# A change to a kernel

A Trainium2 kernel in raw Bass. Each change is traced through the code before it is run; then its result is given, and at the end why.

## The inputs

From the reference program:

~~~python
D_MODEL = 2048
BATCH = 1
SEQ = 512
DEPTH = 1
SB_HEADS = 8
SB_HEAD_DIM = 128
SB_WIDTH = SB_HEADS * SB_HEAD_DIM
SB_BLOCK = 128
HG_HEADS = 8
HG_KEY_DIM = 128
HG_VAL_DIM = 128
HG_K_WIDTH = HG_HEADS * HG_KEY_DIM
HG_V_WIDTH = HG_HEADS * HG_VAL_DIM
HG_CHUNK = 64
IN_COLS = 3 * SB_WIDTH + 2 * HG_K_WIDTH + 2 * HG_V_WIDTH + 2 * D_MODEL
D_FF = 5632
CONV_WIDTH = 3
EPS = 1e-6
kernel_name = "hybrid_stickbreaking_hgrn2_convffn"
_drawn_inputs = setup_inputs
def setup_inputs(seed: int = 0) -> dict:
    key = jax.random.key(seed)
    ks = jax.random.split(key, 16)
    f32 = jnp.float32
    nrm = lambda k, shape, s: jax.random.normal(k, shape, f32) * s
    return {
        "x": nrm(ks[0], (BATCH, SEQ, D_MODEL), 1.0),
        "g_mix": 1.0 + nrm(ks[1], (DEPTH, D_MODEL), 0.02),
        "w_in": nrm(ks[2], (DEPTH, D_MODEL, IN_COLS), D_MODEL ** -0.5),
        "g_q": 1.0 + nrm(ks[3], (DEPTH, SB_HEAD_DIM), 0.02),
        "g_k": 1.0 + nrm(ks[4], (DEPTH, SB_HEAD_DIM), 0.02),
        "lb_logits": nrm(ks[5], (DEPTH + 1, HG_K_WIDTH), 0.5),
        "g_hg_out": 1.0 + nrm(ks[6], (DEPTH, HG_VAL_DIM), 0.02),
        "p_a": nrm(ks[7], (DEPTH, SB_WIDTH, D_MODEL), SB_WIDTH ** -0.5),
        "p_b": nrm(ks[8], (DEPTH, HG_V_WIDTH, D_MODEL), HG_V_WIDTH ** -0.5),
        "w_o": nrm(ks[9], (DEPTH, D_MODEL, D_MODEL), D_MODEL ** -0.5),
        "g_ffn": 1.0 + nrm(ks[10], (DEPTH, D_MODEL), 0.02),
        "w_up": nrm(ks[11], (DEPTH, D_MODEL, 2 * D_FF), D_MODEL ** -0.5),
        "conv_w": nrm(ks[12], (DEPTH, CONV_WIDTH, 2 * D_FF), CONV_WIDTH ** -0.5),
        "conv_b": nrm(ks[13], (DEPTH, 2 * D_FF), 0.02),
        "w_down": nrm(ks[14], (DEPTH, D_FF, D_MODEL), D_FF ** -0.5),
    }
def setup_inputs(seed=0):
    import zlib
    import numpy as np
    out = dict(_drawn_inputs(seed))
    spreads = {}
    factors = {'g_mix': 4.102,
     'g_q': 28.393,
     'g_k': 26.674,
     'lb_logits': 2.908,
     'g_hg_out': 8.0,
     'g_ffn': 13.263,
     'conv_b': 13.085}
    for name, (base, spread) in spreads.items():
        noise = np.random.default_rng([zlib.crc32(name.encode()), seed]).standard_normal(out[name].shape)
        drawn = base * np.exp(spread * noise) if base else spread * noise
        out[name] = __import__('jax').numpy.asarray(drawn.astype(out[name].dtype))
    for name, factor in factors.items():
        out[name] = (out[name] * factor).astype(out[name].dtype)
    return out
~~~

## The kernel

This version passes the check below. Parts that the changes do not touch are left out, as marked.

~~~python
import numpy as np
import concourse.bass as bass
from concourse import mybir
F32 = mybir.dt.float32
F32R = mybir.dt.float32r
I32 = mybir.dt.int32
ALU = mybir.AluOpType
ACT = mybir.ActivationFunctionType
P = 128
SEQ = 512
DM = 2048
KT = DM // P
# ... lines 13 to 17 left out
MASKED = -(2.0 ** 100)
UK = 8
UC = UK * P
WSLOTS = 4
LEAD = 2
NB = SEQ // P
SUB = [2, 8, 32]
VC4 = 192
STAGE4 = SEQ + NB * VC4
HEAD_UNITS = 14
HEAD_TILES = 7
HEADS_PER_BODY = 2
BODY1 = HEADS_PER_BODY * HEAD_UNITS
UNITS1 = HEADS * HEAD_UNITS
UNITS2 = 2 * KT
UNITS3 = 2 * KT
GROUP = 4
GATES = 2 * KT
GATE_TILES = 8
GATE_PAIRS = (GATES - GATE_TILES) // 2
PAIR_SLOTS = GATE_PAIRS * (KT // 2)
START_G = UNITS1
START_P = START_G + 2 * GATE_TILES
START2 = START_P + PAIR_SLOTS
RAWS, PLACES = 3, 3
FOURTH = 11
START3 = START2 + UNITS2
START4 = START3 + UNITS3
HALF = SEQ // 2
KP = KT // 2
CYCLE = KP + GROUP
RING = 6
SC = 4 * P
WC = 7 * P
GROUPS_F = [[0, 1]] + [list(range(4 * g + 2, 4 * g + 6)) for g in range(10)] + [[FT - 2, FT - 1]]
STAGES, END_STAGES, END = 2, 8, 168
LAST = 2
XS = [(0, 1), (1, 2), (2, 3), (3, 4)] + [(k, k + 2) for k in range(4, KT, 2)]
WARM, HALVED = 14, 3
ROUNDED = 2
def feed_forward_slots():
    def whole(c, g):
        nonlocal d
        d += 1
        return (c, d - 1, GROUPS_F[g], True, True)
    slots, d = [], 0
    for f in range(FT):
        slots += [("up", f, kp) for kp in range(KP)]
        if 2 <= f < 6:
            slots += [("down", [whole(c, 0), whole(c + 1, 0)]) for c in range(4 * (f - 2), 4 * (f - 1), 2)]
        elif f >= 6:
            slots += [("down", [whole(c, (f - 2) // 4)]) for c in range((f - 2) % 4 * 4, (f - 2) % 4 * 4 + 4)]
    def pair(c):
        nonlocal d
        d += 2
        return [("down", [(c, d - 2, GROUPS_F[10], True, False)]),
                ("down", [(c, d - 2, GROUPS_F[11], False, True), (c + 1, d - 1, GROUPS_F[11], True, False)]),
                ("down", [(c + 1, d - 1, GROUPS_F[10], False, True)])]
    slots += pair(8)
    slots += [("down", [whole(c, 11), whole(c + 1, 11)]) for c in range(0, 8, 2)]
    return slots + pair(10) + pair(12) + pair(14)
TABLE = feed_forward_slots()
SLOTS = len(TABLE)
NPRE, NGATE, BATCH = 24, PAIR_SLOTS // 2, 12
LANES = 3
UPS = [sum(t[0] == "up" for t in TABLE[NPRE:n]) for n in range(SLOTS + 1)]
START_F = [TABLE.index(("up", f, 0)) for f in range(FT)]
assert [t[1] for t in TABLE[:NPRE]] == [f for f in range(3) for _ in range(KP)] and NPRE % RING == 0
assert SLOTS == 528
DOWNS = sorted((d, c) for t in TABLE if t[0] == "down" for c, d, _, _, last in t[1] if last)
assert END == min(part[1] for t in TABLE[START_F[-1] + CYCLE:] for part in t[1])
assert [d for d, c in DOWNS] == list(range((len(GROUPS_F) - 1) * KT + 8))
S4, A12, A22, A11, S1, S3, S2 = range(7)
B21, B22, B11, T1, T3, T2, T4 = range(7)
PRODUCTS = [(A11, B11, 0, 0), (S2, T2, 0, 1), (A12, B21, 1, 0), (S4, B22, 1, 1),
            (A22, T4, 2, 0), (S1, T1, 2, 1), (S3, T3, 3, 0)]
DVE_STEPS4 = 7
WIDE = 7
WIDE_PRODUCTS = [(A11, B11), (S2, T2), (S3, T3), (A22, T4), (S1, T1), (A12, B21), (S4, B22)]
EARLY = 3
# ... lines 98 to 103 stand in the diff
ROW = [0, 512, 896, 1152, 1280]
P_MIX, P_FFN, P_CONV = 0, KT, 2 * KT
P_LB0 = P_CONV + 2 * FT * 4
P_LB1 = P_LB0 + HEADS
P_GQ = P_LB1 + HEADS
P_GK, P_GH = P_GQ + 1, P_GQ + 2
NPAR = P_GQ + 3
EXP_LN_SET, SIGMOID_SET = 6, 2
SUMSQ = [{2: "q", 4: "k", 21: "out"}, {6: "q", 7: "k", 21: "out"}]
T_UNITS = [5, 6, 8, 10, 11, 12, 14]
def raw_place(j):
    return j % RAWS if j < FOURTH else (3, 2, 0, 1)[(j - FOURTH) % 4]
def raw_loads(j):
    return sum(raw_place(i) == raw_place(j) for i in range(j + 1))
class Steps:
    def __init__(self, eng, sem):
        self.eng, self.sem, self.base, self.n = eng, sem, 0, 0
    def did(self, ins):
        ins.then_inc(self.sem, 1)
        self.n += 1
    def wait(self, back=0):
        self.eng.wait_ge(self.sem, self.base + (self.n - back))
def build_program(nc, x_t, wstream, wgates, wslots, wfirst, params, out_t):
    gates_dram = nc.dram_tensor("gates_scratch", (KT, 2, P, SEQ), F32, kind="Internal").ap()
    sums_dram = nc.dram_tensor("sums_scratch", (NGATE + NPRE, P, WC), F32, kind="Internal").ap()
    base = (nc.sbuf_base + 63) // 64 * 64
    T = SEQ * 4
    def sb(name, cols, at, dt=F32):
        return nc.alloc_sbuf_tensor_at(name, [P, cols], dt, offset=base + at)
    w_raw = [sb(f"w_raw{j}", UC, 8 * UC * j) for j in range(WSLOTS)]
    w_lo = [sb(f"w_lo{j}", UC, 8 * UC * j, F32R) for j in range(WSLOTS)]
    w_hi = [sb(f"w_hi{j}", UC, 8 * UC * j + 4 * UC, F32R) for j in range(WSLOTS)]
    g_raw = [sb(f"g_raw{j}", WC, 4 * WC * j) for j in range(RAWS)]
    g_hi = [sb(f"g_hi{j}", WC, 4 * WC * (RAWS + 2 * j), F32R) for j in range(PLACES)]
    g_lo = [sb(f"g_lo{j}", WC, 4 * WC * (RAWS + 2 * j + 1), F32R) for j in range(PLACES)]
    assert 4 * WC * (RAWS + 2 * PLACES) <= 8 * WSLOTS * UC
    R1 = 12 * WSLOTS * UC
    R2 = R1 + 2 * KT * T
    R3 = R2 + KT * T
    R4 = R3 + KT * T
    u_both = sb("u_both", 2 * KT * SEQ, R1, F32R)
    u_hi, u_lo = u_both[:, 0:KT * SEQ], u_both[:, KT * SEQ:2 * KT * SEQ]
    m_hi = sb("m_hi", KT * SEQ, R1, F32R)
    m_raw = sb("m_raw", KT * SEQ, R1 + KT * T)
    m_lo = sb("m_lo", KT * SEQ, R1 + KT * T, F32R)
    x_in = sb("x_in", KT * SEQ, R2)
    y_raw = sb("y_raw", KT * SEQ, R2)
    y_lo = sb("y_lo", KT * SEQ, R2, F32R)
    x_sq = sb("x_sq", KT * SEQ, R3)
    y_hi = sb("y_hi", KT * SEQ, R3, F32R)
    NZ = ROW[4]
    za = sb("za", NZ, R3)
    SP = NZ + 3 * P
    OWN = [4 * P, 0, 10 * P, 9 * P]
    sp = sb("sp", SP, R3 + 4 * NZ)
    sp_lo = sb("sp_lo", SP, R3 + 4 * NZ, F32R)
    sp_hi = sb("sp_hi", SP, R3 + 4 * NZ + 4 * SP, F32R)
    assert 13 * P == SP and 4 * NZ + 8 * SP <= 12 * NZ + 4 * (SEQ + 2 * P)
    xl = sb("xl", len(SUB) * STAGE4, R3)
    assert len(SUB) * STAGE4 <= 3 * NZ
    at = R3 + 12 * NZ
    NP = SEQ + SEQ // 2
    prod, prod_lo = sb("prod", NP, 32 * 1024), sb("prod_lo", NP, 32 * 1024, F32R)
    prod_hi = sb("prod_hi", NP, 32 * 1024 + 4 * NP, F32R)
    qn_hi, qn_lo = sb("qn_hi", SEQ, 32 * 1024, F32R), sb("qn_lo", SEQ, 32 * 1024 + T, F32R)
    kn_hi, kn_lo = (sb(n, 2 * P, 32 * 1024 + 2 * T + j * 8 * P, F32R) for j, n in enumerate(("kn_hi", "kn_lo")))
    assert 2 * T + 16 * P <= 8 * NP
    S = sb("S", NB * SEQ, at)
    cq = sb("cq", 6 * P, at + NB * T)
    kc = sb("kc", SEQ, at + NB * T + 4 * 6 * P)
    pre = sb("pre", SEQ, at + NB * T + 4 * 6 * P + T)
    suf = sb("suf", SEQ, at + NB * T + 4 * 6 * P + 2 * T)
    assert at + NB * T + 4 * 6 * P + 3 * T <= R4
    tile = [R4 + j * T for j in range(12)]
    qn, kn, v_in, v_tok = (sb(n, SEQ, tile[j]) for j, n in enumerate(("qn", "kn", "v_in", "v_tok")))
    sq, ms, rs, tmp, r_tok, og = (sb(n, SEQ, tile[4 + j]) for j, n in
                                  enumerate(("sq", "ms", "rs", "tmp", "r_tok", "og")))
    TOP = ROW[2]
    S_hi, S_lo = sb("S_hi", TOP, 40 * 1024, F32R), sb("S_lo", TOP, 40 * 1024 + 4 * TOP, F32R)
    v_hi2, v_lo2 = sb("v_hi2", 2 * P, 40 * 1024 + 8 * TOP, F32R), sb("v_lo2", 2 * P, tile[3], F32R)
# ... lines 184 to 260 left out
    tile_out = sem("tile_out")
# ... lines 262 to 284 left out
    gw_step, gw_sums, gate_step = sem("gw_step"), sem("gw_sums"), sem("gate_step")
# ... lines 286 to 310 left out
    def cols(t, j, n=SEQ):
        return t[:, bass.ds(j * n, n)] if not isinstance(j, int) else t[:, j * n:(j + 1) * n]
    def col(t, j):
        return t[:, bass.ds(j, 1)] if not isinstance(j, int) else t[:, j:j + 1]
# ... lines 315 to 341 left out
    def own_blocks(t):
        a = t[:, 4 * P:4 * P + 1]
        first = bass.AP(tensor=a.tensor, offset=a.offset, ap=[list(a.ap[0]), [3 * P, 2], [1, 2 * P]])
        return (first, 2 * P), (blocks_at(t, 0, 3 * P, NB), P), (blocks_at(t, 10 * P, 2 * P, 2), P)
# ... lines 346 to 393 left out
    with nc.Block() as block:
        @block.sync
        def _(sp_):
            def load_unit(n, slot):
                sp_.dma_start(w_raw[slot][:, :], wstream[n, :, :]
                              if isinstance(n, int) else wstream[bass.ds(n, 1), :, :]
                              .rearrange("o p c -> (o p) c")).then_inc(w_in_slot[slot], 16)
            def load_slot(n, ring):
                sp_.dma_start(w4_raw[ring][:, 0:SC], wslots[n, :, :]
                              if isinstance(n, int) else wslots[bass.ds(n, 1), :, :]
# ... lines 404 to 430 left out
            for j in range(PAIR_SLOTS):
# ... lines 432 to 443 left out
            for slot in range(WSLOTS):
                if slot == 0:
                    sp_.wait_ge(w_ready, START2 - 1)
                else:
                    sp_.wait_ge(w_ready, START2)
                    sp_.wait_ge(unit_done, START2 + slot + 1)
                load_unit(START_P + slot, slot)
            with sp_.Fori(START2 // WSLOTS + 1, START4 // WSLOTS) as r:
                for slot in range(WSLOTS):
                    sp_.wait_ge(unit_done, r * WSLOTS + (slot + 1))
                    load_unit(r * WSLOTS + (slot - PAIR_SLOTS), slot)
# ... lines 455 to 482 left out
        def _(pool):
# ... lines 484 to 535 left out
            def load_gates(c, j):
                src = gates_dram[c, :, :, :] if isinstance(c, int) else \
# ... lines 538 to 584 left out
        def _(act):
# ... lines 586 to 590 left out
            def split_ahead(start, i, body, p):
                q = p + LEAD
                before = PAIR_SLOTS if start >= START_P else 0
                if isinstance(i, int):
                    n = start + i * body + q
                    if WSLOTS + 1 < n < START4:
                        split_hi(n, n % WSLOTS, 16 * ((n - before) // WSLOTS + 1))
                else:
                    assert start % WSLOTS == 0 and body % WSLOTS == 0
                    split_hi(i * body + (start + q), q % WSLOTS,
                             i * (16 * body // WSLOTS) + 16 * ((start + q - before) // WSLOTS + 1))
# ... lines 602 to 725 left out
                if p == 16 + late:
                    act.wait_ge(lev_done, per(2, 2))
                    act.activation(S[:, P:SEQ], Z[2][:, 0:3 * P], ACT.Copy)
                    act.activation(S[:, SEQ + 2 * P:2 * SEQ], Z[3][:, 0:2 * P], ACT.Copy)
                    act.activation(S[:, 2 * SEQ + 3 * P:3 * SEQ], Z[3][:, 2 * P:3 * P],
                                   ACT.Copy).then_inc(cross_ready, 1)
                if p == 18 + late:
                    act.wait_ge(sel_ready, per(2, 2))
                    for b in range(2):
                        ins = act.activation(S_hi[:, ROW[b]:ROW[b + 1]], S[:, b * SEQ + b * P:(b + 1) * SEQ],
                                             ACT.Copy)
                    ins.then_inc(S_hi_ready, 1)
                if p == 19 + late:
                    act.wait_ge(mix_done, per(2, 2))
                    act.activation(cols(y_raw, per(1, HEADS)), misc_b[:, :], ACT.Copy)
                if p == 20:
                    squares_of(misc_b[:, :])
                if p == 21:
                    inv_sqrt_start(ms_ready, nth("out"), rs_ready)
            def phase1_body(i):
                for hh in range(HEADS_PER_BODY):
                    for p in range(HEAD_UNITS):
                        early = i == 0 and hh == 1
                        if not (early and p in (3, 5)):
                            split_ahead(0, i, BODY1, hh * HEAD_UNITS + p)
                        if early and p in (2, 4):
                            split_ahead(0, i, BODY1, hh * HEAD_UNITS + p + 1)
                        if not i == hh == 0:
                            head_steps(i, hh - 1, HEAD_UNITS + p)
                        head_steps(i, hh, p)
            for i in range(HEADS // HEADS_PER_BODY):
                phase1_body(i)
            def gate_hi(j):
                if j % 2 == 0:
                    act.wait_ge(g_raw_in[raw_place(j)], 16 * raw_loads(j))
                else:
                    act.wait_ge(gw_sums, j // 2 + 1)
                act.wait_ge(unit_done, WSLOTS + START_P + ((-1, 0, 0)[j] if j < PLACES else j - PLACES + 1))
                act.activation(g_hi[j % PLACES][:, :], g_raw[raw_place(j)][:, :], ACT.Copy).then_inc(w_hi_ready, 1)
            def gate_copy(k):
                act.wait_ge(gate_step, GATE_STEPS * k)
                for c, b in enumerate(gate_banks(k)):
                    if c < 6:
                        act.wait_ge(early_done, 6 * k + c + 1)
                    else:
                        act.wait_ge(unit_done, gate_unit(k))
                    act.activation(g_parts.rearrange("p (a x) -> p a x", a=2)[:, :, 2 * c * SEQ + HALF:2 * c * SEQ + SEQ],
                                   bank[b].rearrange("p (a c) -> p a c", a=2), ACT.Copy).then_inc(p1_ready, 1)
            def high_sums(kp):
                act.wait_ge(t_ready, kp + 1)
                act.activation(t_hi[kp][:, :], t_raw[:, :], ACT.Copy).then_inc(t_hi_ready, 1)
            YC = GROUP * SEQ
            def y_high(c):
                if c == 0:
                    steps.wait()
                if c == 2:
                    act.wait_ge(yb_ready, HEADS)
                act.wait_ge(unit_done, gate_unit(GATE_PAIRS - 2) + c + 1)
                act.activation(y_hi[:, c * YC:(c + 1) * YC], y_raw[:, c * YC:(c + 1) * YC],
                               ACT.Copy).then_inc(y_hi_ready, 1)
            for u in range(2 * GATE_TILES):
                if u + LEAD < 2 * GATE_TILES:
                    split_ahead(START_G, 0, 0, u)
                if u == 2 * GATE_TILES - 1:
                    gate_hi(0)
                if u == 0:
                    load_tables(EXP_LN_SET)
                head_steps(HEADS // HEADS_PER_BODY, -1, HEAD_UNITS + u)
                if u in T_UNITS:
                    high_sums(T_UNITS.index(u))
            for j in range(PAIR_SLOTS):
                if j == 0:
                    gate_hi(1)
                if j + 2 < PAIR_SLOTS:
                    gate_hi(j + 2)
                else:
                    if j + 2 == PAIR_SLOTS:
                        act.wait_ge(w_ready, START2)
                    split_ahead(START_P, 0, 0, j)
                if j % KP == KP - 1 and j // KP < WIDE_PAIRS:
# ... lines 806 to 813 stand in the diff
                    for p in range(2):
                        split_ahead(START2, i, 2 * 2, 2 * c + p)
                        if p == 0:
                            act.wait_ge(gate_in[c], i * 16 + 16)
                            act.activation(g_in[c][:, :], g_in[c][:, :], ACT.Sigmoid).then_inc(gate_sig, 1)
                        if p == 1:
                            act.wait_ge(m_raw_ready, i * 2 + (c + 1))
                            act.activation(cols(m_hi, i * 2 + c), cols(m_raw, i * 2 + c),
                                           ACT.Copy).then_inc(m_hi_ready, 1)
            def tile3(c):
                i = c // 2
                act.wait_ge(tile_out, 2 + TILES3 + c + 1)
                if c % 2 == 0 and i >= 3:
                    act.wait_ge(v_ready, i - 2)
                at_ = SEQ * (1 - c % 2)
                act.activation(v_raw[i % 3][:, at_:at_ + SEQ], hb[c % 2][:, :], ACT.Copy,
                               scale=col(par, P_FFN + c)).then_inc(v_raw_ready, 1)
                act.activation(sq[:, :], hb[c % 2][:, :], ACT.Square).then_inc(h_sq_ready, 1)
            def hi_kp(i):
                act.wait_ge(t_ready, KP + i + 1)
                act.activation(v_hi[i][:, 0:3 * HALF], v_raw[i % 3][:, 0:3 * HALF], ACT.Copy)
                act.activation(v_hi[i][:, 3 * HALF:VC], t_raw[:, :], ACT.Copy).then_inc(v_hi_ready, 1)
            def hi_slot(n):
                if exists(n):
                    at_, ring, loads = place(n)
                    if is_up(n) and not summed(n):
                        act.wait_ge(w4_sums, sums_before(n) + 1)
                    else:
                        act.wait_ge(w4_in[ring], loads * 16)
                    width = WC if is_up(n) else SC
                    act.activation(w4_hi[ring][:, 0:width], w4_raw[ring][:, 0:width], ACT.Copy).then_inc(w4_hi_ready, 1)
            for i in range(KP - 1):
                for p in range(4):
                    split_ahead(START3, i, 4, p)
                    if p == 0 and 0 < i < 6:
                        hi_kp(i - 1)
                    if p % 2 == 1:
                        tile3(2 * i + p // 2)
            split_ahead(START3, KP - 1, 4, 0)
            split_ahead(START3, KP - 1, 4, 1)
            act.wait_ge(unit_done, WSLOTS + START4 - 2)
            hi_kp(5)
            hi_slot(0)
            hi_kp(6)
            hi_slot(1)
            tile3(KT - 2)
            hi_slot(2)
            def p1_copy(n, f):
                act.wait_ge(slot_done, place(n)[0] - n_since(n, f))
                if f > 1:
                    act.wait_ge(first_out, 1)
                    act.wait_ge(up_out, (f - 1))
                elif f > 0:
                    act.wait_ge(up_out, 1)
                b0 = 4 * (f == 1)
                act.activation(g_sum[:, 0:HALF], bank[b0][:, 0:HALF], ACT.Copy).then_inc(p1_ready, 1)
            def low_halves(f, late):
                if late:
                    act.wait_ge(slot_done, START_F[f] + KP)
                    act.wait_ge(s_raw_ready, f)
                    act.activation(part_list(late_sum, 4), bank_halves(EARLY, 7, 1),
                                   ACT.Copy).then_inc(low_copied, 1)
                else:
                    act.wait_ge(early_done, 6 * WIDE_PAIRS + f - WIDE + 1)
                    act.wait_ge(up_out, f - 1)
                    act.activation(part_list(early_sum, EARLY), bank_halves(0, EARLY, 1),
                                   ACT.Copy).then_inc(low_copied, 1)
            def n_since(n, f):
                return n - (START_F[f] + KP)
            def conv_term(n, f, which):
                fn = f
                act.wait_ge(a_ready, fn * 2 + (which + 1))
                if f > 0:
                    act.wait_ge(s_raw_ready, fn)
                at_ = fn * 4 + (P_CONV + 4 * FT * which)
                act.activation((y_gate, y_val)[which][:, :], a_pad[which][:, PAD:PAD + SEQ], ACT.Identity,
                               scale=col(par, at_ + 2), bias=col(par, at_ + 3)).then_inc(conv_start, 1)
            def silu(n, f):
                act.wait_ge(conv_ready, (f + 1))
                act.activation(y_gate[:, :], y_gate[:, :], ACT.Silu).then_inc(silu_ready, 1)
# ... lines 894 to 988 left out
        def _(dve):
# ... lines 990 to 994 left out
            def split_ahead(start, i, body, p):
                q = p + LEAD
                if isinstance(i, int):
                    n = start + i * body + q
                    if WSLOTS + 1 < n < START4:
                        split_lo(n, n % WSLOTS)
                else:
                    split_lo(i * body + (start + q), q % WSLOTS)
# ... lines 1003 to 1326 left out
            def phase1_body(i):
                for hh in range(HEADS_PER_BODY):
                    for p in range(HEAD_UNITS):
# ... lines 1330 to 1337 left out
                        split_ahead(0, i, BODY1, hh * HEAD_UNITS + p)
# ... lines 1339 to 1371 left out
                dve.tensor_tensor(t_lo[kp][:, :], t_raw[:, :], t_hi[kp][:, :].bitcast(F32),
                                  ALU.subtract).then_inc(t_kp_ready, 1)
            def gate_sums(j):
                w, u = g_raw[raw_place(j)], j // 2
                dve.wait_ge(g_raw_in[raw_place(j)], 16 * raw_loads(j))
                dve.tensor_tensor(blocks(w, S1, 2).rearrange("p (a c) -> p a c", a=2),
                                  blocks(w, 0).unsqueeze(1).broadcast_to((P, 2, P)),
                                  blocks(w, A22, 2).rearrange("p (a c) -> p a c", a=2),
                                  ALU.add).then_inc(gw_step, 1)
                dve.wait_ge(gw_step, u * 2 + 1)
                dve.tensor_tensor(blocks(w, S2), blocks(w, S1), blocks(w, A11), ALU.add).then_inc(gw_step, 1)
                dve.wait_ge(gw_step, u * 2 + 2)
                dve.tensor_tensor(blocks(w, S4), blocks(w, A12), blocks(w, S2), ALU.add).then_inc(gw_sums, 1)
            def gate_lo(j):
                dve.wait_ge(w_hi_ready, START_P + j + 1)
                dve.tensor_tensor(g_lo[j % PLACES][:, :], g_raw[raw_place(j)][:, :],
                                  g_hi[j % PLACES][:, :].bitcast(F32), ALU.subtract).then_inc(w_ready, 1)
            def wide_early(k):
                dve.wait_ge(p1_ready, gate_copies(k) + EARLY)
                dve.tensor_tensor(gate_high(0, EARLY), gate_high(0, EARLY), gate_low(0, EARLY),
                                  ALU.add).then_inc(gate_step, 1)
            def wide_late(k):
                dve.wait_ge(p1_ready, gate_copies(k) + 7)
                dve.tensor_tensor(gate_high(EARLY, 7 - EARLY), gate_high(EARLY, 7 - EARLY), gate_low(EARLY, 7 - EARLY),
                                  ALU.add).then_inc(gate_step, 1)
            def wide_step(k):
                dve.wait_ge(gate_step, GATE_STEPS * k + 1)
                dve.tensor_tensor(gate_low(0), gate_high(1), gate_high(0), ALU.subtract).then_inc(gate_step, 1)
            def wide_pair(k, q):
                done, stores = GATE_STEPS * k, 16 * ((GATE_TILES + 2 * k) // 2)
                two = lambda t: t.rearrange("p (a c) -> p a c", a=2)
                if q == 1:
                    dve.wait_ge(gate_step, done + 3)
                    dve.tensor_tensor(gate_low(1), gate_low(0), gate_high(2), ALU.subtract).then_inc(gate_step, 1)
                    dve.scalar_tensor_tensor(out=gate_high(1), in0=gate_high(4), scalar=-1.0, in1=gate_low(0),
                                             op0=ALU.mult, op1=ALU.subtract).then_inc(gate_step, 1)
                    dve.wait_ge(gate_stored[1], stores)
                    dve.wait_ge(gate_step, done + 4)
                    dve.tensor_tensor(two(g_out[1][:, :]), gate_low(1).unsqueeze(1).broadcast_to((P, 2, HALF)),
                                      gate_high(3, 2), ALU.add).then_inc(gate_step, 1)
                if q == 2:
                    dve.wait_ge(gate_stored[0], stores)
                    dve.wait_ge(gate_step, done + 5)
                    dve.tensor_tensor(two(g_out[0][:, :]), gate_high(5, 2), gate_high(0, 2),
                                      ALU.add).then_inc(gate_step, 1)
                if q > 1:
                    dve.wait_ge(gate_step, done + (7, 6)[q - 2])
                    dve.tensor_tensor(g_out[q - 2][:, :], g_out[q - 2][:, :], r_tok[:, :],
                                      ALU.mult).then_inc(tile_out, 1)
            YC = GROUP * SEQ
            def y_low(c):
                dve.wait_ge(y_hi_ready, c + 1)
                dve.tensor_tensor(y_lo[:, c * YC:(c + 1) * YC], y_raw[:, c * YC:(c + 1) * YC],
                                  y_hi[:, c * YC:(c + 1) * YC].bitcast(F32), ALU.subtract).then_inc(y_ready, 1)
            for u in range(2 * GATE_TILES):
                if u in T_UNITS:
                    kp = T_UNITS.index(u)
                    u_whole(kp)
                    if kp > 0:
                        low_sums(kp - 1)
                    u_sums(kp)
                if u == T_UNITS[-1] + 1:
                    low_sums(KP - 2)
                if u + LEAD < 2 * GATE_TILES:
                    split_ahead(START_G, 0, 0, u)
                if u == 2 * GATE_TILES - 2:
                    gate_sums(1)
                if u == 2 * GATE_TILES - 1:
                    gate_lo(0)
                head_steps(HEADS // HEADS_PER_BODY, -1, HEAD_UNITS + u)
                if u > 0 and u % 2 == 0:
                    gate_tile(u // 2 - 1)
            for j in range(PAIR_SLOTS):
                if j == 0:
                    gate_lo(1)
                k, q = j // KP - 1, j % KP
                first = j + 3 < PAIR_SLOTS and (q == KP - 2 or (k >= 0 and q == 0))
                if k >= 0 and q == 0:
                    wide_early(k)
                if first:
# ... lines 1452 to 1457 stand in the diff
                    split_lo(START_P + j + 2, (j + 2) % WSLOTS)
                if k >= 0 and q == 0:
                    wide_step(k)
                if j + 3 < PAIR_SLOTS and j % 2 == 0 and not first:
                    gate_sums(j + 3)
                if k >= 0 and 0 < q < 4:
                    wide_pair(k, q)
                if j == 0:
                    gate_tile(GATE_TILES - 1)
                    u_whole(KP - 1)
                if j == 2:
                    u_sums(KP - 1)
                if j == 4:
# ... lines 1471 to 1487 stand in the diff
                        g = g_in[c][:, p * SEQ:(p + 1) * SEQ]
                        if p == 0:
                            dve.wait_ge(gate_sig, i * 2 + (c + 1))
                        dve.wait_ge(unit_done, i * 4 + (WSLOTS + START2 + 2 * c + p + 1))
                        dve.tensor_tensor((tmp, og)[p][:, :], bank[BANKS2[2 * c + p]][:, :], g,
                                          ALU.mult).then_inc(tile_out, 1)
                        if p == 1:
                            mr = cols(m_raw, i * 2 + c)
                            dve.wait_ge(tile_out, i * 4 + (2 + TILES2 + 2 * c + 2))
                            dve.tensor_tensor(mr, tmp[:, :], og[:, :], ALU.add).then_inc(m_raw_ready, 1)
                            dve.wait_ge(m_hi_ready, i * 2 + (c + 1))
                            dve.wait_ge(m_raw_ready, i * 2 + (c + 1))
                            dve.tensor_tensor(cols(m_lo, i * 2 + c), mr, cols(m_hi, i * 2 + c).bitcast(F32),
                                              ALU.subtract).then_inc(m_ready, 1)
            two_branches(0)
            with dve.Fori(1, KT // 2) as i:
                two_branches(i)
            steps.did(dve.memset(og[:, :], 0.0))
            steps.wait()
            acc0 = steps.n
            def tile3(c):
                j, i = c % 2, c // 2
                done = START3 + 2 * c + 2 if i < KP - 1 else START4 - 1 + j
                dve.wait_ge(xr_in[j], 16 * i + 16)
                if i > 0:
                    dve.wait_ge(h_stored[j], 16 * i)
                dve.wait_ge(unit_done, WSLOTS + done)
                dve.tensor_tensor(hb[j][:, :], bank[BANKS3[j]][:, :], xr[j][:, :], ALU.add).then_inc(tile_out, 1)
                dve.wait_ge(h_sq_ready, c + 1)
                steps.wait()
                steps.did(dve.tensor_tensor(og[:, :], og[:, :], sq[:, :], ALU.add))
            def t_sums(i):
                v = v_raw[i % 3]
                dve.wait_ge(v_raw_ready, 2 * i + 2)
                if i > 0:
                    dve.wait_ge(v_ready, i)
                dve.tensor_tensor(part(t_raw, 0), part(v, 3), part(v, 2), ALU.subtract).then_inc(t_step, 1)
                dve.tensor_tensor(part(t_raw, 1), part(v, 1), part(v, 3), ALU.subtract)
                dve.wait_ge(t_step, 2 * KP + 2 * i + 1)
                dve.tensor_tensor(part(t_raw, 2), part(v, 1), part(t_raw, 0), ALU.subtract).then_inc(t_step, 1)
                dve.wait_ge(t_step, 2 * KP + 2 * i + 2)
                dve.tensor_tensor(part(t_raw, 3), part(v, 0), part(t_raw, 2), ALU.subtract).then_inc(t_ready, 1)
            def lo_kp(i):
                dve.wait_ge(v_hi_ready, i + 1)
                dve.tensor_tensor(part(v_lo[i], 0, 3), part(v_raw[i % 3], 0, 3), part(v_hi[i], 0, 3).bitcast(F32),
                                  ALU.subtract)
                dve.tensor_tensor(part(v_lo[i], 3, 4), t_raw[:, :], part(v_hi[i], 3, 4).bitcast(F32),
                                  ALU.subtract).then_inc(v_ready, 1)
            def sums(n):
                if not exists(n) or not is_up(n) or summed(n):
                    return
                both = n >= START_F[WIDE]
                if both and n % 2:
                    return
                at_, ring, loads = place(n)
                u, k = sums_before(n), ring % 2
                w = w4_two[ring // 2][:, :].rearrange("p (s c) -> p s c", s=2)
                w = w if both else w[:, k:k + 1, :]
                m = 1 + both
                def two(j):
                    return w[:, :, j * P:(j + 1) * P]
                def two_by_two(j):
                    return w[:, :, j * P:(j + 2) * P].rearrange("p s (a c) -> p s a c", a=2)
                for i in range(m):
                    dve.wait_ge(w4_in[ring + i], loads * 16)
                dve.tensor_tensor(two_by_two(S1), two(0).unsqueeze(2).broadcast_to((P, m, 2, P)),
                                  two_by_two(A22), ALU.add).then_inc(w4_step, 1)
                dve.wait_ge(w4_step, u * 2 + 1)
                dve.tensor_tensor(two(S2), two(S1), two(A11), ALU.add).then_inc(w4_step, 1)
                dve.wait_ge(w4_step, u * 2 + 2)
                dve.tensor_tensor(two(S4), two(A12), two(S2), ALU.add).then_inc(w4_sums, 1)
            def lo_slot(n):
                if exists(n):
                    at_, ring, loads = place(n)
                    width = WC if is_up(n) else SC
                    dve.wait_ge(w4_hi_ready, at_ + 1)
                    dve.tensor_tensor(w4_lo[ring][:, 0:width], w4_raw[ring][:, 0:width],
                                      w4_hi[ring][:, 0:width].bitcast(F32), ALU.subtract).then_inc(w4_ready, 1)
            for i in range(KP - 1):
                for p in range(4):
                    split_ahead(START3, i, 4, p)
# ... lines 1569 to 1574 left out
            split_ahead(START3, KP - 1, 4, 0)
            split_ahead(START3, KP - 1, 4, 1)
# ... lines 1577 to 1782 left out
        def _(pe):
            pe.sem_inc(unit_done, WSLOTS)
            def three(out, slot, kk, hi, lo, first, last):
                wh = w_hi[slot][:, kk * P:(kk + 1) * P]
                wl = w_lo[slot][:, kk * P:(kk + 1) * P]
                nc.tensor.matmul(out, wh, hi, start=first, stop=False)
                nc.tensor.matmul(out, wh, lo, start=False, stop=False)
                return nc.tensor.matmul(out, wl, hi, start=False, stop=last)
            def unit(n, slot, b, hi, lo, k0, first, last, ready=None, step=None, middle=None, at_=UK // 2):
                pe.wait_ge(w_ready, n + 1)
                for kk in range(UK):
# ... lines 1794 to 1797 left out
                    ins = three(bank[b][:, :], slot, kk, cols(hi, k0 + kk), cols(lo, k0 + kk),
                                first and kk == 0, last and kk == UK - 1)
                ins.then_inc(unit_done, 1)
            def first_products(n, kk0, kk1):
                b, k0, first, last = n % 2, UK * (n // 2), n < 2, n >= 2
                for kk in range(kk0, kk1):
# ... lines 1804 to 1807 left out
                    nc.tensor.matmul(bank[b][:, :], wh, cols(u_hi, k), start=first and kk == 0, stop=False)
# ... lines 1809 to 2032 left out
            def first_y_unit(p):
                out = bank[BANKS2[p]][:, :]
                block = lambda t, kk: t[p][:, kk * P:(kk + 1) * P]
                pe.wait_ge(w_hi_ready, START2 + p + 1)
# ... lines 2037 to 2044 left out
                pe.wait_ge(w_ready, START2 + p + 1)
# ... lines 2046 to 2048 left out
            for j in range(PAIR_SLOTS):
# ... lines 2050 to 2056 left out
            for p in range(2, 4):
                pe.wait_ge(p1_ready, last_copies + 4 + p)
                unit(START2 + p, p, BANKS2[p], y_hi, y_lo, UK * (p % 2), True, True, y_ready, GROUP)
            with pe.Fori(1, KT // 2) as i:
                for p in range(4):
                    pe.wait_ge(tile_out, i * 4 + (TILES2 + p - 1))
                    unit(i * 4 + (START2 + p), p, BANKS2[p], y_hi, y_lo, UK * (p % 2), True, True)
# ... lines 2064 to 2145 left out
            def in_halves(ring, at_, fs, first):
                for half in range(2):
                    here = slice(HALF * half, HALF * (half + 1))
                    out = bank[half][:, 0:HALF]
                    for kk, f in enumerate(fs, at_):
                        wh, wl = (t[ring][:, kk * P:(kk + 1) * P] for t in (w4_hi, w4_lo))
                        sh, sl = s_hi[f % 8][:, here], s_lo[f % 8][:, here]
                        nc.tensor.matmul(out, wh, sh, start=first and f == fs[0], stop=False)
                        nc.tensor.matmul(out, wh, sl, start=False, stop=False)
                        ins = nc.tensor.matmul(out, wl, sh, start=False, stop=not first and f == fs[-1])
                    if half == 0 and not first:
                        ins.then_inc(half_done, 1)
                return ins
            def down_slot(n):
# ... lines 2160 to 2163 left out
                for c, d, fs, first, last in entry(n)[1]:
                    pe.wait_ge(s_ready, fs[-1] + 1)
                    down_free(d)
                    if d == DOWNS[-1][0]:
                        pe.wait_ge(w4_ready, at_ + 1)
                        ins = in_halves(ring, kk, fs, first)
                        continue
                    out = down_bank(d)[:, :]
                    for k, f in enumerate(fs, kk):
                        wh = w4_hi[ring][:, k * P:(k + 1) * P]
                        nc.tensor.matmul(out, wh, s_hi[f % 8][:, :], start=first and f == fs[0], stop=False)
# ... lines 2175 to 2198 left out
def weight_stream(w_in, p_a, p_b, w_o):
    s = np.empty((START4 - PAIR_SLOTS, P, UC), np.float32)
# ... lines 2201 to 2215 left out
def gate_slots(w_in):
# ... lines 2217 to 2219 left out
    return np.concatenate([a21, a12, a22, a11], axis=-1).reshape(PAIR_SLOTS, P, SC)
# ... lines 2221 to 2263 left out
~~~

## The check

Each version is built for the chip and then run in the instruction-level simulator with its race detector on. The run must end, and the outputs must be finite and agree with the reference within bounds. A version can fail by a data race, a semaphore race, a deadlock, NaN or inf, wrong values, a read of memory that it has not written, or a refusal by the build. The simulator fills memory that was never written with NaN and refuses most reads of bytes that still belong to an earlier tile. The race detector takes semaphore waits and drains, with what follows from them, as order. Queue order serves between TensorE's matmuls and transposes, except in the row-tile case below; on another engine it does not order a compute instruction's write after an earlier compute instruction's read, whatever the distance. It also counts as data races, when nothing orders them, two engines on one PSUM bank and 32-partition quadrant, reads included; two matmuls from different row tiles of one tiling mode into one bank and quadrant; and two Pool instructions in which different Q7 cores both read or both write the same 16 partitions, the cores being counted from each operand's start partition. A wait on an engine's compute instruction covers its earlier compute instructions. Most reads of SBUF or PSUM bytes last written under another tensor's name are refused, padding included.

## Change 1, to the kernel above

~~~diff
--- before.py
+++ after.py
@@ -98,6 +98,7 @@
 WIDE_PAIRS = GATE_PAIRS
 SPLIT = 4
 GATE_STEPS = 7
+Y_SLOTS = [1, 3, 4, 5]
 TILES_G = HEADS * HEAD_TILES
 TILES2 = TILES_G + GATES
 TILES3 = TILES2 + 2 * KT
@@ -806,8 +807,8 @@
                     gate_copy(j // KP)
                 if j == 3:
                     high_sums(KP - 1)
-                if j > PAIR_SLOTS - KP and j % 2 == 1:
-                    y_high((j - (PAIR_SLOTS - KP)) // 2)
+                if j - (PAIR_SLOTS - KP) in Y_SLOTS:
+                    y_high(Y_SLOTS.index(j - (PAIR_SLOTS - KP)))
             load_tables(SIGMOID_SET)
             with act.Fori(0, KT // 2) as i:
                 for c in range(2):
@@ -1452,6 +1453,11 @@
                     gate_sums(j + 3)
                 if k >= 0 and q == 0:
                     wide_late(k)
+                if j == PAIR_SLOTS - 2:
+                    y_low(1)
+                if j == PAIR_SLOTS - 1:
+                    y_low(2)
+                    y_low(3)
                 if j + 2 < PAIR_SLOTS:
                     gate_lo(j + 2)
                 else:
@@ -1471,17 +1477,16 @@
                     low_sums(KP - 1)
                 if j == PAIR_SLOTS - 3:
                     y_low(0)
-                if j == PAIR_SLOTS - 2:
-                    y_low(1)
-            y_low(2)
-            y_low(3)
             def two_branches(i):
                 for c in range(2):
                     for p in range(2):
-                        split_ahead(START2, i, 2 * 2, 2 * c + p)
-                        if isinstance(i, int) and c == p == 0:
+                        first = isinstance(i, int) and c == 0
+                        if not (first and p == 1):
+                            split_ahead(START2, i, 2 * 2, 2 * c + p)
+                        if first and p == 0:
                             wide_early(GATE_PAIRS - 1)
                             wide_late(GATE_PAIRS - 1)
+                            split_ahead(START2, i, 2 * 2, 1)
                             wide_step(GATE_PAIRS - 1)
                             for q in range(1, 4):
                                 wide_pair(GATE_PAIRS - 1, q)
~~~

### Trace

1. The hunks in order.
 - `Y_SLOTS = [1, 3, 4, 5]` is a new Python constant.
 - ACT: `y_high` 0..3 moves from slots j = 89, 91, 93, 95 to 89, 91, 92, 93. It touches `y_raw`, `y_hi`, `y_hi_ready`.
 - DVE: `y_low(1)` goes to j = 94 ahead of `split_lo`; `y_low(2)` and `y_low(3)` go to j = 95 ahead of `split_lo`. It touches `y_lo`, `y_ready`.
 - DVE: the old calls of `y_low(1)`, `y_low(2)` and `y_low(3)` are removed.
 - DVE `two_branches(0)`: the split at position 1 moves between `wide_late(11)` and `wide_step(11)`. It touches `w_lo`, `w_ready`.

2. Constants. KT = 16, KP = 8, GATE_PAIRS = 12, PAIR_SLOTS = 96, START_P = 128, START2 = 224. The last pair begins at slot 88.

3. Each `y_high` once? j - 88 in `[1, 3, 4, 5]` gives indices 0, 1, 2, 3 at 89, 91, 92, 93. For j < 88 the difference is negative and not in the list. Chunks still rise, so `y_hi_ready` c+1 still means chunk c.

4. Can ACT block itself? At j = 92 `gate_hi(94)` waits `unit_done` for 4 + 128 + 92, so products 0..91 are done. At j = 93 `gate_hi(95)` waits for products 0..92. `y_high(c)` waits `gate_unit(GATE_PAIRS - 2) + c + 1`. `gate_unit` is left out; read as the end of pair 10, this is product 88 + c, so 90 and 91 for c = 2 and 3. Both are already covered by the gate waits. None depends on a later ACT instruction.

5. What does `y_high(3)` lose? At j = 95 it stood behind `gate_copy(11)`, whose part c = 6 waits `unit_done` at `gate_unit(11)`, the end of all products. Now products 93..95 may still run. Does chunk 3 of `y_hi` (R3 + 24 KiB to R3 + 32 KiB) hold something they read? The rows for `t_hi` and `t_lo` are left out. The printed wait matches one kp per chunk: `t_raw` has four HALF parts in the later use, 4 KiB high plus 4 KiB low, 8 KiB per kp, just the 8 KiB of a chunk. Chunk 3 then belongs to kp 3, read by product 91, and the wait names it. Chunk 2 likewise waits for product 90. The layout itself cannot be confirmed.

6. Does `g_parts` share R3? `gate_copy(11)` writes it at j = 95, when `y_hi` chunks 0..2 are already live in both versions, and the old `y_high(3)` came after it and before `wide_early(11)` read it. An overlap would already have spoiled values, so R3 and `g_parts` are disjoint. Its stride of `2 * c * SEQ` and offset HALF fit the unused B12 quarter of `u_both`.

7. Sources of `y_high(2)` and `y_high(3)`: `y_raw` columns of heads 8..15 are ordered by `act.wait_ge(yb_ready, HEADS)` in the call for c = 2. `y_high(3)` follows it on the same engine, and semaphores do not fall here. Closed.

8. Do the moved `y_low` calls read finished data? Each begins with `dve.wait_ge(y_hi_ready, c + 1)`. ACT has issued calls 1, 2, 3 at j = 91, 92, 93. `y_lo` overwrites `y_raw` in its own chunk only, and the ACT reader of that chunk is the instruction waited for. `y_ready` still counts in the order 0, 1, 2, 3.

9. A cycle at j = 94? ACT waits `w_ready >= START2` = 224, met by `gate_lo(95)` at DVE j = 93, before `y_low(1)`. `y_low(1..3)` need ACT work of j <= 93. ACT's `split_hi(224)` then frees DVE's `split_lo(224)`. No loop there. The SP load of slot 3 waits `unit_done` 228, which is product 95, fed by the same `gate_lo(95)`.

10. Splits in `two_branches(0)`: position 0 is n = 226, then `wide_early(11)`, `wide_late(11)`, then position 1, n = 227. At c = 0, p = 1 `first` is true and the split is skipped; at c = 1 `first` is false and 228, 229 follow. Under `Fori`, `isinstance(i, int)` is false, and all four run. `w_ready` order is kept, none missing or doubled.

11. New dependency: the split of 227 needs ACT's `split_hi(227)`. ACT issues it after `split_hi(226)` and after `act.wait_ge(gate_in[c], i * 16 + 16)` with the sigmoid for c = 0. Formerly DVE finished `wide_pair(11)` before asking for 227. Does the first `gate_in[0]` load need the outputs of pair 11? By data it needs gate tile 0, made in the START_G units; pair 11 makes the last tiles. If the queue that loads it first issues pair 11's stores, which wait for `tile_out` of `wide_pair(11)`, then DVE, ACT and that queue would wait in a ring. The body of Pool's code and the rest of `load_gates` are left out, so the ring is possible but not shown.

12. Other edges of that move: ACT's `split_hi(227)` stands before `act.wait_ge(m_raw_ready, ...)`, so it does not need DVE's first product. `gate_copy(11)` is at ACT j = 95, earlier than this split, and its `gate_step` wait of 77 is met by `wide_pair(10, 3)` at DVE j = 91. Thus `wide_early` and `wide_late` can finish.

13. Memory of 227: `split_lo` writes `w_lo[3]` over `w_raw[3]`, bytes 24..28 KiB. The load came after all products, and the high half is signalled first. `wide_step(11)` touches only the gate parts. `m_raw` at R1 + 32 KiB is still written after `wide_pair(11)`, with `tile_out` waited for.

14. PE side: `first_y_unit` and units 226, 227 wait on `w_ready`, copies and `y_ready`; all of these now arrive no later relative to one another, except that the splits of 224 and 225 stand behind `y_low` calls, which need no PE work beyond product 91. No operand shape or engine changed.

15. Weighing. No certain fault follows from the printed lines. Two places stay open: a ring through the first gate load (step 11), which would be a certain hang, and reuse of `y_hi` chunk 3 under products 93..95 (step 5), a possible race. The riskiest new access is the `y_high(3)` write at j = 93, closed by `act.wait_ge(unit_done, gate_unit(GATE_PAIRS - 2) + c + 1)`. The forecast is that the version passes, with the deadlock as the main alternative.

Verdict before the run: it passes the check (chance of passing: 69 in 100).

### Result

The version passed the check. It also gave the right result on a Trainium2 chip.

## Why change 1 passed

A near version failed with a data race:

~~~text
RaceCondition: Single-core race (core 0)
WRITE(g_out0_129) without proper synchronization with prior op READ(g_out0_129) that updates gate_stored0 to 256, but this WRITE only waited on gate_stored0 >= 240. The prior op is SDMA packets on SWDGE queue 0 (qPoolDynamic) engines 0,1,2,3,4,5,6,7,8,9,10,11,12,13,14,15 (#320 on engine 0).
Prior Instruction I-1421 :  PL DMACopy wait:S[tile_out]>=89 out=[dt.float32@gates_scratch_set+1966080:[[512, 128], [1, 512]]] in=[dt.float32@g_out0_129_set:[[512, 128], [1, 512]]] queue=qPoolDynamic mode=Copy oob_is_err=True cce_op=AluOpType.bypass single_packet=False ant_dge_precooked=False  update:S[gate_stored0]+=16
[cut]
~~~

From that version to this one:

~~~diff
--- before.py
+++ after.py
@@ -1481,8 +1481,11 @@
                 for c in range(2):
                     for p in range(2):
-                        split_ahead(START2, i, 2 * 2, 2 * c + p)
-                        if isinstance(i, int) and c == 0 and p == 1:
+                        first = isinstance(i, int) and c == 0
+                        if not (first and p == 1):
+                            split_ahead(START2, i, 2 * 2, 2 * c + p)
+                        if first and p == 0:
                             wide_early(GATE_PAIRS - 1)
                             wide_late(GATE_PAIRS - 1)
+                            split_ahead(START2, i, 2 * 2, 1)
                             wide_step(GATE_PAIRS - 1)
                             for q in range(1, 4):
~~~

The easiest thing to break was the order of `tile_out` increments. With the offset in `2 + TILES2 + ...`, TILES_G = 56 and 30 gate tiles, the count is 88 before `wide_pair(11, 2)`. That call must make it 89, because Pool stores tile 30 on `tile_out` >= 89; the message's offset 1966080 is 30 × 65536.

The near version ran the last pair at `c == 0 and p == 1`, after the p = 0 product `(tmp, og)[p]` with its `.then_inc(tile_out, 1)`. That product supplied 89. The store then read `g_out[0]` before the last pair had written it, and `wide_pair` wrote it after waiting only `stores` = 16 × 15 = 240, while the store completes at 256. The write is likely `two(g_out[0][:, :])`, the pair's first write to that buffer; the message names only the buffer.

Here `if first and p == 0:` puts all of pair 11 before that product, so 89 and 90 come from `g_out[0]` and `g_out[1]`, and the product is 91. The kernel before the change had the same order through `c == p == 0`. In the code `tile_out` is a bare count. That Pool takes the 89th increment as tile 30 comes from the message, since Pool's store lines are left out.

The trace in hindsight. The forecast was right. Steps 8 to 10 carried it for the moved calls and splits. The `tile_out` order was never tested against Pool's threshold; step 13 only says "with `tile_out` waited for".

Step 12 is false in "met by `wide_pair(10, 3)` at DVE j = 91": q = 3 increments only `tile_out`, and `gate_step` reaches 77 in `wide_pair(10, 2)` at j = 90. Step 14 is false in "need no PE work beyond product 91": ACT issues `y_high(3)` after `gate_hi(95)`, which waits for products 0..92.

Steps 4, 5, 6 and 11 rested on left-out lines or inference. The pass settles the hang of step 11 for this program, and the simulator found no race for step 5.

To carry over. When work that increments a counting semaphore is moved past another increment of it, recount which instruction supplies each threshold that a consumer on another queue waits for, and whether that consumer's buffer is written by then.
